# A change to a kernel

A Trainium2 kernel in raw Bass. Each change is traced through the code before it is run; then its result is given, and at the end why.

## The inputs

From the reference program:

~~~python
D_MODEL = 2048
BATCH = 1
SEQ = 512
DEPTH = 1
DEC_BATCH = 8
DEC_SEQ = 8
PAST_LEN = 512
PAGE_SIZE = 128
H_RET = 8
DK_RET = 128
DV_RET = 256
RET_CHUNK = 128
H_SB = 8
D_SB = 128
SB_BLOCK = 128
SB_BIAS_INIT = -8.0
ROPE_BASE = 10000.0
EPS_RMS = 1e-6
EPS_GN = 1e-5
W_RET_QK = H_RET * DK_RET
W_RET_V = H_RET * DV_RET
W_SB = H_SB * D_SB
SPLITS = (W_RET_QK, W_RET_QK, W_RET_V, W_RET_V, W_SB, W_SB, W_SB, W_SB, D_MODEL, D_MODEL)
IN_COLS = 2 * W_RET_QK + 2 * W_RET_V + 4 * W_SB + 2 * D_MODEL
kernel_name = 'retention_stickbreaking_gated_hybrid_step'
_drawn_inputs = setup_inputs
def setup_inputs(seed: int = 0) -> dict:
    key = jax.random.key(seed)
    ks = jax.random.split(key, 14)
    n_pages = PAST_LEN // PAGE_SIZE
    n_used = DEC_BATCH * n_pages
    n_pool = n_used + n_used // 4
    f32 = jnp.float32
    x_prompt = jax.random.normal(ks[0], (BATCH, SEQ, D_MODEL), f32)
    x_sample = jax.random.normal(ks[1], (DEC_BATCH, DEC_SEQ, D_MODEL), f32)
    state_ret = 0.5 * jax.random.normal(ks[2], (DEPTH, DEC_BATCH, H_RET, DK_RET, DV_RET), f32)
    cache_sb_k = jax.random.normal(ks[3], (DEPTH, n_pool, PAGE_SIZE, H_SB, D_SB), f32)
    cache_sb_v = jax.random.normal(ks[4], (DEPTH, n_pool, PAGE_SIZE, H_SB, D_SB), f32)
    page_table = jax.random.permutation(ks[5], n_pool)[:n_used].reshape(DEC_BATCH, n_pages).astype(jnp.int32)
    norm_gain = 1.0 + 0.01 * jax.random.normal(ks[6], (DEPTH, D_MODEL), f32)
    w_in = jax.random.normal(ks[7], (DEPTH, D_MODEL, IN_COLS), f32) * D_MODEL ** -0.5
    sb_bias = SB_BIAS_INIT + 0.1 * jax.random.normal(ks[13], (DEPTH, H_SB), f32)
    ret_gn_gain = 1.0 + 0.01 * jax.random.normal(ks[8], (DEPTH, W_RET_V), f32)
    w_ret_proj = jax.random.normal(ks[9], (DEPTH, W_RET_V, D_MODEL), f32) * W_RET_V ** -0.5
    w_sb_proj = jax.random.normal(ks[10], (DEPTH, W_SB, D_MODEL), f32) * W_SB ** -0.5
    w_out = jax.random.normal(ks[11], (DEPTH, D_MODEL, D_MODEL), f32) * D_MODEL ** -0.5
    final_norm_gain = 1.0 + 0.01 * jax.random.normal(ks[12], (D_MODEL,), f32)
    return {'x_prompt': x_prompt, 'x_sample': x_sample, 'state_ret': state_ret,
            'cache_sb_k': cache_sb_k, 'cache_sb_v': cache_sb_v, 'page_table': page_table,
            'norm_gain': norm_gain, 'w_in': w_in, 'sb_bias': sb_bias, 'ret_gn_gain': ret_gn_gain,
            'w_ret_proj': w_ret_proj, 'w_sb_proj': w_sb_proj, 'w_out': w_out,
            'final_norm_gain': final_norm_gain}
def setup_inputs(seed=0):
    import zlib
    import numpy as np
    out = dict(_drawn_inputs(seed))
    spreads = {}
    factors = {'cache_sb_k': 8.0,
     'cache_sb_v': 8.0,
     'norm_gain': 3.785,
     'sb_bias': 8.0,
     'ret_gn_gain': 8.0,
     'w_sb_proj': 8.0,
     'final_norm_gain': 5.807}
    for name, (base, spread) in spreads.items():
        noise = np.random.default_rng([zlib.crc32(name.encode()), seed]).standard_normal(out[name].shape)
        drawn = base * np.exp(spread * noise) if base else spread * noise
        out[name] = __import__('jax').numpy.asarray(drawn.astype(out[name].dtype))
    for name, factor in factors.items():
        out[name] = (out[name] * factor).astype(out[name].dtype)
    return out
~~~

## The kernel

This version passes the check below. Parts that the changes do not touch are left out, as marked.

~~~python
from contextlib import ExitStack
import numpy as np
import concourse.bass as bass
from concourse import mybir
F32 = mybir.dt.float32
F32R = mybir.dt.float32r
I32 = mybir.dt.int32
ALU = mybir.AluOpType
ACT = mybir.ActivationFunctionType
P = 128
D_MODEL = 2048
SEQ = 512
NB, TS = 8, 8
NS = NB * TS
T = SEQ + NS
# ... lines 16 to 21 left out
QK = 4
# ... lines 23 to 30 left out
ZS0, ZN0, ZW = 1280, 1536, 1600
# ... lines 32 to 49 left out
PER_C = per(4, dve0=1, dve1=1, mg_in0=48, mg_in1=48, mg_used=2, t_ready=2, rh_done=2, merged=2, t_made=4)
class Tally:
    def __init__(self, eng, sems):
        self.eng, self.sems, self.n, self.loop = eng, sems, {}, None
    def value(self, name):
# ... lines 55 to 57 left out
        i, first, each, _ = self.loop
        return i * each.get(name, 0) + (n - first * each.get(name, 0))
    def take(self, name, k=1):
        self.n[name] = self.n.get(name, 0) + k
        self.eng.wait_ge(self.sems[name], self.value(name))
# ... lines 63 to 77 left out
    def enter(self, i, first, each):
        self.loop = (i, first, each, dict(self.n))
    def leave(self, turns):
        _, _, each, before = self.loop
        for name, n in self.n.items():
            one = n - before.get(name, 0)
            assert one == (each.get(name, 0) if one else 0), (name, one, each.get(name, 0))
            self.n[name] = before.get(name, 0) + one * turns
        self.loop = None
def build(nc, x_prompt, x_sample, state_ret, cache_k, cache_v, page_table, norm_gain, w_in, sb_bias, gn_gain,
# ... lines 88 to 90 left out
    with ctx:
# ... lines 92 to 95 left out
        S = {n: ctx.enter_context(nc.semaphore(n)) for n in names}
# ... lines 97 to 104 left out
        XH, _ = sb("XH", [P, KT, T], F32R)
        XL, _ = sb("XL", [P, KT, T], F32R)
        t_at = top[0]
        TH, tl_at = sb("TH", [P, 3, 8, HALF], F32R)
        TL, _ = sb("TL", [P, 3, 8, HALF], F32R)
        raw_at = top[0]
        RAW, _ = sb("RAW", [P, 5, 8, P])
        HI, _ = sb("HI", [P, 3, 8, P], F32R)
        LO, _ = sb("LO", [P, 3, 8, P], F32R)
        IDENT, _ = sb("IDENT", [P, P])
        SBB, _ = sb("SBB", [P, H])
        BIAS, _ = sb("BIAS", [P, 1])
        PT, _ = sb("PT", [1, NB * PAGES], I32)
        SSQ, _ = sb("SSQ", [P, 8])
        RSTD, _ = sb("RSTD", [P, 8])
        ws = top[0]
        XN, _ = sb("XN", [P, 5, D_MODEL], at=t_at)
        JUNK, _ = sb("JUNK", [P, D_MODEL], at=raw_at + 2 * 4096)
        QK_, at = sb("QK_", [P, 2, T], at=ws)
        VG, at = sb("VG", [P, 2, T], at=at)
        KN, _ = sb("KN", [P, 5, P], at=at)
        GS_T, _ = sb("GS_T", [P, 2, T], at=at)
        LH, at = sb("LH", [P, ZS0], F32R, at=at)
        NGB, _ = sb("NGB", [P, D_MODEL], at=at)
        RLR, _ = sb("RLR", [P, 8, T], at=at)
        RLB, _ = sb("RLB", [P, 8, T], F32R, at=at)
        KV, at = sb("KV", [P, NB, 4 * P], at=at)
        UO, _ = sb("UO", [P, 2, P], at=at)
        OV, _ = sb("OV", [P, 2, P], at=at)
        ZQ, at = sb("ZQ", [P, 4 * P], at=at)
        RHB, _ = sb("RHB", [P, 8, T], F32R, at=at)
        T1R, _ = sb("T1R", [P, 8, HALF], at=at)
        NGR, _ = sb("NGR", [1, D_MODEL], at=at)
        ZZ, at = sb("ZZ", [P, ZW + 24], at=at)
        LO_, _ = sb("LO_", [P, ZS0], F32R, at=at)
        LL, at = sb("LL", [P, ZW], at=at)
        VN, at = sb("VN", [P, 5, P], at=at)
        QS, at = sb("QS", [P, NS + 24], at=at)
        MATSR, at = sb("MATSR", [P, 2, P], F32R, at=at)
        GG, at = sb("GG", [P, T], at=at)
        KEEP, at = sb("KEEP", [P, 2, NS], at=at)
# ... lines 146 to 148 left out
        TLR, _ = sb("TLR", [P, 3, 8, HALF], at=tl_at)
# ... lines 150 to 154 left out
        RTT, _ = sb("RTT", [P, 2, T], at=at)
# ... lines 156 to 159 left out
        RVT, _ = sb("RVT", [P, 2, T], at=at)
# ... lines 161 to 165 left out
        KD, _ = sb("KD", [P, 4, P], at=at + 1024)
        KS, _ = sb("KS", [NS, P], at=at)
        KSB, _ = sb("KSB", [P, 2, P], F32R, at=at + 4096)
# ... lines 169 to 194 left out
        GT, _ = sb("GT", [P, 2, T], at=t_at + 50688)
# ... lines 196 to 199 left out
        Z = [ctx.enter_context(nc.psum_tensor(f"Z{s}", [P, 512], F32)) for s in range(4)]
        def acc(s):
            return ACC[s][:, :, 0:HALF]
        def one(ap):
            return ap.rearrange("p (o n) -> p o n", o=1)
# ... lines 205 to 210 left out
        def x_part(kh, th, low=False):
# ... lines 212 to 219 left out
        def _(sp):
            t = Tally(sp, S)
            rot = [0]
            def weights(w, col, half):
                s = rot[0] % 2
                rot[0] += 1
                t.room(f"raw_free{s}")
                src = w[half * 1024:(half + 1) * 1024, bass.ds(col, P)].rearrange("(k p) n -> p k n", p=P)
                sp.dma_start(RAW[:, s], src).then_inc(S[f"raw_in{s}"], 16)
# ... lines 229 to 238 left out
            sp.dma_start(KEEP[:, :, :].rearrange("p a n -> p (a n)"), c_mats[:, 3, :]).then_inc(S["vecs"], 16)
            sp.dma_start(SBB[:], sb_bias[0:1, :].broadcast_to([P, H])).then_inc(S["vecs"], 16)
# ... lines 241 to 275 left out
            def pair(w, c1, c2):
                upper_blocks(w, c1, c2)
                lower_blocks(w, c1, c2)
# ... lines 279 to 285 left out
            def gates_out(dst, c, buf, s):
                t.take("sig_made")
                sp.dma_start(dst[c:c + 2].rearrange("c p n -> p c n"), buf[:, :, :]).then_inc(S[f"g_out{s}"], 16)
# ... lines 289 to 357 left out
            with sp.Fori(1, 4) as i:
# ... lines 359 to 362 left out
                t.leave(3)
# ... lines 364 to 395 left out
            for k in range(4, 8):
                pair(w_in[0], C_GS + 2 * k * P, C_GS + (2 * k + 1) * P)
# ... lines 398 to 407 left out
            pair(w_in[0], C_RQ, C_RK)
            gates_out(d_gs, 12, RQK, 0)
            pair(w_in[0], C_RV, C_RV + P)
            gates_out(d_gs, 14, RG, 1)
            pair(w_in[0], C_RG, C_RG + P)
            def head_loads(h, a):
                pair(w_in[0], C_RQ + h * P, C_RK + h * P)
# ... lines 415 to 419 left out
                pair(w_in[0], C_RV + h * DV, C_RV + h * DV + P)
                states_early(h - 1)
                pair(w_in[0], C_RG + h * DV, C_RG + h * DV + P)
# ... lines 423 to 430 left out
            with sp.Fori(2, H) as i:
                t.enter(i, 2, PER_RET)
                head_loads(i, i - 1)
                t.leave(H - 2)
            a = H - 1
            for k in range(8):
                pair(w_in[0], C_GR + 2 * k * P, C_GR + (2 * k + 1) * P)
# ... lines 438 to 455 left out
                    gates_out(d_gr, 2 * (k - 2), (RQK, RCS, RQK, RG, RQK, RG)[k - 2], k % 2)
                if k == 2:
                    states_late(a)
            t.past("lo_made", 5)
            weights(w_ret[0], 0, 0)
            t.past("lo_made", 6)
            weights(w_ret[0], 0, 1)
            t.skip("lo_made", 7)
            gates_out(d_gr, 12, RQK, 0)
# ... lines 465 to 488 stand in the diff
            block_of(w_out[0], P, 0, 3, "a21_in")
            couple(6)
            block_of(w_out[0], P, 1, 4, "a22_early")
            couple(7)
            def residual(c):
                cols = slice(c * P, (c + 1) * P)
                sp.dma_start(HH[:, 0:4, cols], x_prompt[0, :, cols].rearrange("(n p) d -> p n d", p=P))\
                    .then_inc(S[f"h_in{c % 4}"], 16)
                sp.dma_start(HH[0:NS, 4, cols], x_sample.rearrange("b t n -> (b t) n")[:, cols])\
# ... lines 498 to 502 left out
            def final_weight(k):
                if k >= 2:
                    sp.wait_ge(S["weighed"], k - 1)
                src = final_gain[2 * k * P:2 * (k + 1) * P].rearrange("(o n) -> o n", o=1).broadcast_to([P, 2 * P])
                sp.dma_start(F2[:, k % 2, :], src).then_inc(S[f"fg_in{k % 2}"], 16)
            for k in range(1, 8):
                upper_blocks(w_out[0], 2 * k * P, (2 * k + 1) * P)
                if k == 1:
                    sp.wait_ge(S["lows_made"], 23)
                    sp.wait_ge(S["mg_used"], KT)
# ... lines 513 to 535 left out
        def _(pe):
            t = Tally(pe, S)
            slot, group, unsaid = [0], [0], [None]
            def quarter(xh, xl, k0, first, last, to):
                s, a = slot[0] % 4, group[0] % 2
                slot[0] += 1
                if first:
                    t.room(f"acc_read{a}")
                t.take(f"w_full{s}")
                for k in range(QK):
                    for w, x in ((HI, xh), (HI, xl), (LO, xh)):
                        for half in range(2):
                            mm = pe.matmul(ACC[a][:, half, 0:HALF], w[:, s // 2, s % 2 * QK + k, :],
                                           x[:, k0 + k, half * HALF:(half + 1) * HALF],
                                           start=first and k == 0 and w is HI and x is xh,
# ... lines 551 to 605 left out
            OPER = [(x_part(0, 0), x_part(0, 0, True)), (TH[:, 0], TL[:, 0]), (TH[:, 1], TL[:, 1]),
# ... lines 607 to 636 left out
            def pair(after, oper=OPER, hook=None):
                for n in range(7):
                    product(n, oper, hook)
                    after(n)
                t.skip("hi_made", 7)
                t.skip("lo_made", 7)
                t.skip("comb", 7)
                t.skip("p1_copied")
# ... lines 645 to 666 left out
            def suffix(j, col, later):
                n = BLK[j][1]
                for jj in (j, *later):
                    oo, m = BLK[jj]
                    for part in (LH, LO_):
                        mm = pe.matmul(Z[2][:, col + n - m:col + n], MATSR[:, 0 if jj == j else 1, :],
                                       part[:, oo:oo + m], start=jj == j and part is LH,
                                       stop=jj == (j, *later)[-1] and part is LO_)
                return mm
            def sb_attention(q):
# ... lines 677 to 706 left out
                if q == 4:
                    t.skip("l_ready", 3)
                    t.take("lh_done", 3)
# ... lines 710 to 722 left out
                if q == 7:
                    group_back()
                if q == 9:
                    t.take("a_ready", 3)
                    t.take("vn", 2)
                    t.room("z_read2")
                    for j, (o, n) in enumerate(BLK):
                        mm = pe.matmul(Z[2][:, SEQ - n:SEQ], VN[:, j, :], ZZ[:, o:o + n], start=j == 0, stop=j == 3)
                    mm.then_inc(S["z_dve2"], 1)
                if q == 9:
# ... lines 733 to 750 stand in the diff
                    t.room("z_read3")
                    for g in range(2):
                        for c in range(PAGES + 1):
                            for j in range(4):
                                b = 4 * g + j
                                if c == 0:
                                    t.take(f"v_in{b}", 64)
                                a0 = (ZS0 + c * NS if c < PAGES else ZN0) + b * TS
                                mm = pe.matmul(Z[3][32 * j:32 * j + 32, g * P:(g + 1) * P], ZZ[:, a0:a0 + 32],
# ... lines 760 to 776 left out
            def sb_head(first, new):
                for u in range(2):
                    def after(n):
                        if first and u == 0 and n in (0, 2):
                            pe.wait_ge(S["lows_made"], 3 + n // 2)
                        if first and u == 0 and n == 1:
# ... lines 783 to 787 left out
                    pair(after)
            def nothing(n):
# ... lines 790 to 798 left out
            with pe.Fori(2, H) as i:
                t.enter(i, 2, PER_SB)
                sb_head(False, True)
                t.leave(H - 2)
            sb_head(False, False)
            pair(nothing)
# ... lines 805 to 812 left out
            with pe.Fori(1, 4) as i:
                t.enter(i, 1, PER_PSB)
                for p in range(4):
                    unit(RHB, RLB, 0, "act", units=1)
                t.leave(3)
# ... lines 818 to 913 left out
            def head(attend):
                for u in range(3):
                    def after(n):
# ... lines 917 to 969 left out
            for p in range(1, 7):
                def after(n):
# ... lines 972 to 1015 left out
        def _(act):
            t = Tally(act, S)
            splits = [0]
            def split():
# ... lines 1020 to 1025 left out
                act.activation(HI[:, s // 2, s % 2 * QK:(s % 2 + 1) * QK, :], RAW[:, r, (n % 2) * QK:(n % 2 + 1) * QK, :],
                               ACT.Copy).then_inc(S[f"hi_full{s}"], 1)
            act.preload_act_table_set("natural_log_exp_and_others")
            for n in range(6):
# ... lines 1030 to 1039 left out
                if n == 0:
                    act.wait_ge(S["consts"], 32)
                    act.activation(MATSR[:, :, :], UO[:, :, :], ACT.Copy).then_inc(S["mats_r"], 1)
# ... lines 1043 to 1055 left out
            def hi(n, first=False, pos=None):
# ... lines 1057 to 1065 left out
                if first and n in (1, 2):
# ... lines 1067 to 1070 left out
                act.activation(HI[:, SLOT[pos]], RAW[:, SRC[n]], ACT.Copy).then_inc(S["hi_made"], 1)
            def pair(dst, ready, after, first=False, made=0):
                for n in range(7):
                    if n >= made:
                        hi(n, first)
                    if n == 3:
                        ready()
                        t.past("prod", 1)
                        act.activation(dst[:, 0, 0:HALF], BANK[0], ACT.Copy).then_inc(S["p1_copied"], 1)
                    after(n)
                t.skip("prod", 7)
                t.skip("sum_made", 4)
                t.skip("comb", 7)
# ... lines 1084 to 1098 left out
            def evacuate(s, dst):
                t.take(f"acc_act{s}")
                act.activation(two(dst), acc(s), ACT.Copy).then_inc(S["h0_ev"], 1)
                act.drain().then_inc(S[f"acc_read{s}"], 1)
            def softplus(lo, hi_, parts):
                act.activation(LL[:, lo:hi_], ZZ[:, lo:hi_], ACT.Abs)
                act.drain()
                act.activation(LL[:, lo:hi_], LL[:, lo:hi_], ACT.Exp, scale=-1.0)
                act.drain()
                act.activation(LL[:, lo:hi_], LL[:, lo:hi_], ACT.Ln, bias=1.0).then_inc(S["w_ln"], parts)
            def even_keys(b):
                t.take("z_act0")
                act.activation(KV[:, b, :], Z[0][:, :], ACT.Copy).then_inc(S["z_read0"], 1)
            def query_logits(copy):
                t.take("z_act3")
                act.activation(ZQ[:, :], Z[3][:, :], ACT.Copy).then_inc(S["zq_ready"], 1)
                act.drain().then_inc(S["z_read3"], 1)
            def logits_back(g):
                t.take("z_act3")
                act.activation(ZZ[:, ZS0:ZN0].rearrange("p (c b t) -> p c b t", c=PAGES, b=NB)
# ... lines 1119 to 1122 left out
            def weights_of(j):
                o, n = SEG[j]
                t.take("x_ready")
                act.activation(ZZ[:, o:o + n], ZZ[:, o:o + n], ACT.Exp).then_inc(S["a_ready"], 1)
            def sb_attention(n, a):
                if n == 2:
                    act.activation(BIAS[:, 0:1], SBB[:, bass.ds(a, 1)], ACT.Copy)
                    act.drain()
                    for g, (o, m) in enumerate(SEG):
                        t.take(f"z_act{g}")
                        act.activation(ZZ[:, o:o + m], Z[g][:, 0:m], ACT.Identity, scale=SCALE, bias=BIAS[:, 0:1])
                        act.drain().then_inc(S[f"z_read{g}"], 1)
                    t.take("z_act3")
                    act.activation(ZZ[0:NS, ZN0:ZW], Z[3][0:NS, 0:NS], ACT.Identity, scale=SCALE,
                                   bias=BIAS[0:NS, 0:1])
                    act.activation(QS[:, 0:NS], QK_[:, 0, SEQ:T], ACT.Copy).then_inc(S["qs"], 1)
                    act.drain().then_inc(S["z_read3"], 1)
                if n == 3:
                    softplus(0, ZS0, 3)
                    even_keys(0)
                if n == 4:
                    even_keys(2)
                    t.take("k_out", 32)
                    for o, m in SEG:
                        t.take("l_ready")
                        act.activation(LH[:, o:o + m], LL[:, o:o + m], ACT.Copy).then_inc(S["lh_done"], 1)
# ... lines 1149 to 1156 left out
                    act.activation(GG[:, :], GG[:, :], ACT.Ln, bias=1.0).then_inc(S["ln_made"], 1)
                if n == 6:
                    even_keys(4)
                    logits_back(0)
                if n == 7:
                    even_keys(6)
                    weights_of(0)
                if n == 8:
                    query_logits(1)
                    weights_of(1)
# ... lines 1167 to 1176 stand in the diff
                    act.activation(ZZ[0:NS, ZN0:ZW], ZZ[0:NS, ZN0:ZW], ACT.Exp).then_inc(S["a_ready"], 1)
            def new_keys():
                t.take("z_act0")
                act.activation(KN[:, 0:4, :], Z[0][:, :].rearrange("p (n d) -> p n d", n=4), ACT.Copy)\
                    .then_inc(S["kn"], 1)
                act.drain().then_inc(S["z_read0"], 1)
            def x_high(to, raw, k):
                act.wait_ge(S["t_raw"], k)
# ... lines 1185 to 1193 stand in the diff
                        sb_attention(7 * u + n, a)
                        if new and 7 * u + n == 10:
# ... lines 1196 to 1202 stand in the diff
                if q == 7:
                    x_high(TH[:, 1], TLR[:, 1], 2)
                    evacuate(1, QK_[:, 1, :])
                if q == 8:
                    x_high(TH[:, 0], TLR[:, 0], 3)
                if q == 10:
                    x_high(TH[:, 2], TLR[:, 2], 4)
                    new_keys()
                if q == 11:
                    evacuate(0, VG[:, 0, :])
# ... lines 1213 to 1224 left out
            with act.Fori(2, H) as i:
                t.enter(i, 2, PER_SB)
                sb_head(i - 1, True)
                t.leave(H - 2)
# ... lines 1229 to 1231 left out
            def branch_high(k):
                act.activation(RHB[:, k:k + 2, :], RLR[:, k:k + 2, :], ACT.Copy).then_inc(S["rh_done"], 1)
# ... lines 1234 to 1240 left out
            pair(QK_, first_out, beside_third)
# ... lines 1242 to 1250 left out
            for k in range(16):
# ... lines 1252 to 1263 left out
                act.activation(two(MO[:, s, :]), acc(s), ACT.Copy).then_inc(S["m_ready"], 1)
                act.drain().then_inc(S[f"acc_read{s}"], 1)
            def rstd(lo, hi_):
# ... lines 1267 to 1270 left out
                act.activation(NM5[:, lo:hi_], MV[:, lo:hi_, 0], ACT.Copy, scale=-1.0)
                act.drain()
                for c in range(lo, hi_):
                    act.activation(NM5[:, c:c + 1], NM5[:, c:c + 1], ACT.Copy, scale=RS5[:, c:c + 1])
# ... lines 1275 to 1281 left out
            def keys_by_sample(j):
                for k in range(2):
                    m = T_KS + 2 * j + k
                    ins = act.activation(KMB[:, :, j % 2, k, :], KSB[:, :, :].bitcast(F32), ACT.Copy,
                                         scale=TAB[:, m:m + 1])
                ins.then_inc(S["km"], 1)
# ... lines 1288 to 1302 left out
            def ret_new(n):
                if n == 8:
                    t.past("comb", 0)
                    t.settle()
                    for a, b in ((0, 64), (64, 0)):
                        ins = act.activation(RTT[b:b + 64, :, :], RQK[a:a + 64, :, :], ACT.Copy)
                    ins.then_inc(S["swapped"], 1)
                if n == 17:
                    for g, z in ((0, 2), (1, 1)):
                        t.take(f"z_act{z}")
                        act.activation(RVN[:, 0:4, g * P:(g + 1) * P], Z[z][:, :].rearrange("p (n d) -> p n d", n=4),
                                       ACT.Copy).then_inc(S["rvn"], 1)
# ... lines 1315 to 1326 left out
            def head(a):
                for u, dst in enumerate((RQK, RVT, RG)):
# ... lines 1329 to 1337 left out
                    def after(n):
# ... lines 1339 to 1348 left out
            for k in range(3, 8):
# ... lines 1350 to 1356 left out
                def after(n):
# ... lines 1358 to 1365 left out
            for u in range(8):
# ... lines 1367 to 1375 left out
                def after(n):
# ... lines 1377 to 1383 left out
            def r_high(k):
                act.activation(XH[:, k:k + 2, :], RRAW[:, k:k + 2, :], ACT.Copy).then_inc(S["rh_done"], 1)
# ... lines 1386 to 1415 left out
            def late_high(c0):
                t.take("t_ready")
                act.activation(MQH[:, 1:3, bass.ds(c0, 1), :].rearrange("p a k n -> p a (k n)"), two(MGI[:, 1, 0, :]),
                               ACT.Copy).then_inc(S["rh_done"], 1)
            def t_high(j, lo_, hi_, raws):
                act.wait_ge(S["t_made"], raws)
                act.activation(TTH[:, j, lo_:hi_, :], TRAW[:, j, lo_:hi_, :], ACT.Copy).then_inc(S["rh_done"], 1)
# ... lines 1423 to 1453 left out
            def scaled(n):
                act.activation(HH[:, n, :], HH[:, n, :], ACT.Copy, scale=RSTD[:, n:n + 1]).then_inc(S["y_act"], 1)
            for p in range(7):
                def after(n):
# ... lines 1458 to 1460 left out
                def ready():
                    if p == 0:
                        act.wait_ge(S["mg_used"], KT)
                pair((YA, YB)[p % 2], ready, after, p == 0, 4 if p == 0 else 0)
            for pos, n in enumerate(LAST):
                hi(n, False, pos)
                if pos == 2:
                    t.past("prod", 1)
                    act.activation(YB[:, 0, 0:HALF], BANK[0], ACT.Copy).then_inc(S["p1_copied"], 1)
# ... lines 1470 to 1483 left out
        def _(dve):
            t = Tally(dve, S)
            splits = [0]
            def split():
# ... lines 1488 to 1491 left out
                part = slice(s % 2 * QK, (s % 2 + 1) * QK)
                dve.tensor_tensor(LO[:, s // 2, part, :], RAW[:, r, (n % 2) * QK:(n % 2 + 1) * QK, :],
                                  HI[:, s // 2, part, :].bitcast(F32), ALU.subtract).then_inc(S[f"w_full{s}"], 1)
                if n % 2:
                    dve.drain().then_inc(S[f"raw_free{r}"], 1)
            def scale_rows(n):
                rows = P if n < 4 else NS
                dve.wait_ge(S["rs0"], n + 1)
                dve.scalar_tensor_tensor(XN[0:rows, n, :], XN[0:rows, n, :], RSTD[0:rows, n:n + 1], NGB[0:rows, :],
                                         ALU.mult, ALU.mult).then_inc(S["xs_ready"], 1)
            def scale_half(a):
                dve.wait_ge(S["rs0"], 1)
                part = slice(a * 1024, (a + 1) * 1024)
                dve.scalar_tensor_tensor(XN[:, 0, part], XN[:, 0, part], RSTD[:, 0:1], NGB[:, part],
                                         ALU.mult, ALU.mult).then_inc(S["xs_ready"], 1)
# ... lines 1507 to 1514 left out
            for n in range(5):
# ... lines 1516 to 1518 left out
                for g in range(4):
                    dve.wait_ge(S["xh_done"], 4 * n + g + 1)
                    xc = slice(n * P, n * P + rows)
                    dve.tensor_tensor(XL[:, 4 * g:4 * g + 4, xc],
                                      Z[g][:, :].rearrange("p (k n) -> p k n", k=4)[:, :, 0:rows],
                                      XH[:, 4 * g:4 * g + 4, xc].bitcast(F32), ALU.subtract).then_inc(S["xl_done"], 1)
# ... lines 1525 to 1534 left out
            def finish(dst):
                t.past("prod", -1)
                dve.tensor_tensor(dst[:, 1, 0:HALF], dst[:, 1, 0:HALF], BANK[2], ALU.add).then_inc(S["comb"], 1)
                t.past("prod", 0)
                dve.tensor_tensor(dst[:, 0, HALF:T], dst[:, 0, HALF:T], BANK[3], ALU.add).then_inc(S["comb"], 1)
                dve.drain()
            def sums(early=False):
# ... lines 1542 to 1550 left out
                dve.tensor_tensor(RAW[:, 4], RAW[:, 4 if early else 0], RAW[:, 3], ALU.subtract)
                dve.drain().then_inc(S["sum_made"], 1)
                dve.tensor_tensor(RAW[:, 2], RAW[:, 4], RAW[:, 2], ALU.add).then_inc(S["sum_made"], 1)
            def pair(dst, last, after, made=0):
                if made == 0:
                    lo(0)
                    sums()
                if last is not None:
                    finish(last)
                after(0)
                if made < 3:
                    lo(1)
                after(1)
                if made < 3:
                    lo(2)
                t.take("a12_in", 16)
                dve.tensor_tensor(RAW[:, 4], RAW[:, 1], RAW[:, 4], ALU.subtract).then_inc(S["sum_made"], 1)
                after(2)
                if made < 4:
                    lo(3)
                t.take("p1_copied")
                t.past("prod", 2)
                dve.tensor_tensor(dst[:, 0, HALF:T], dst[:, 0, 0:HALF], BANK[1], ALU.add).then_inc(S["comb"], 1)
                dve.drain()
                after(3)
                lo(4)
                t.past("prod", 3)
                dve.tensor_tensor(dst[:, 1, 0:HALF], dst[:, 0, HALF:T], BANK[2], ALU.add).then_inc(S["comb"], 1)
                dve.drain()
                after(4)
                lo(5)
                t.past("prod", 4)
                dve.tensor_tensor(dst[:, 1, HALF:T], dst[:, 1, 0:HALF], BANK[3], ALU.add).then_inc(S["comb"], 1)
                dve.tensor_tensor(dst[:, 0, HALF:T], dst[:, 0, HALF:T], BANK[3], ALU.add).then_inc(S["comb"], 1)
                after(5)
                lo(6)
                t.past("prod", 5)
                dve.tensor_tensor(dst[:, 0, 0:HALF], dst[:, 0, 0:HALF], BANK[0], ALU.add).then_inc(S["comb"], 1)
                after(6)
                t.skip("hi_made", 7)
                t.skip("prod", 7)
            def argument(to, temp, x):
                t.take("ln_made")
                dve.scalar_tensor_tensor(to[:, :, :], x[:, :, :], 0.0, temp[:, :, :], ALU.min, ALU.subtract)\
# ... lines 1595 to 1599 left out
            def rebuild(to, kh, th):
                dve.tensor_tensor(to, x_part(kh, th).bitcast(F32), x_part(kh, th, True).bitcast(F32), ALU.add)
                dve.drain()
            def x_difference(to, a, b):
                dve.tensor_tensor(to, a, b, ALU.subtract)
                dve.drain().then_inc(S["t_raw"], 1)
            def x_low(to, raw, high):
                t.take("rh_done")
                dve.tensor_tensor(to, raw, high.bitcast(F32), ALU.subtract).then_inc(S["lows_made"], 1)
# ... lines 1609 to 1611 left out
            def log_keep(lo, hi):
                t.take("w_ln")
                dve.scalar_tensor_tensor(LL[:, lo:hi], ZZ[:, lo:hi], 0.0, LL[:, lo:hi], ALU.max, ALU.add)\
                    .then_inc(S["l_raw"], 1)
            def low(dst, src, hi):
                t.take("rh_done")
                dve.tensor_tensor(dst, src, hi.bitcast(F32), ALU.subtract)
            def less_later(j):
                o, n = SEG[j]
                t.take("z_dve2")
                dve.tensor_tensor(ZZ[:, o:o + n], ZZ[:, o:o + n], Z[2][:, 0:n], ALU.subtract).then_inc(S["x_raw"], 1)
# ... lines 1623 to 1635 left out
            def sb_attention(n):
# ... lines 1637 to 1643 left out
                    odd_keys(5)
                    less_later(0)
                if n == 6:
                    odd_keys(7)
                    less_later(1)
                if n == 7:
                    t.take("ln_made")
                    dve.scalar_tensor_tensor(GG[:, :], VG[:, 1, :], 0.0, GG[:, :], ALU.min, ALU.subtract)\
                        .then_inc(S["gate_raw"], 1)
                if n == 8:
# ... lines 1654 to 1674 stand in the diff
                    t.take("z_dve2")
                    dve.tensor_tensor(GG[:, 0:SEQ], Z[2][:, :], GG[:, 0:SEQ], ALU.mult)
                    dve.drain().then_inc(S["z_read2"], 1)
                if n == 12:
                    t.take("z_dve3")
                    dve.tensor_copy(OV[:, :, :], Z[3][:, 0:256].rearrange("p (g d) -> p g d", g=2))\
                        .then_inc(S["o_ev"], 1)
                    dve.drain().then_inc(S["z_read3"], 1)
                if n == 13:
                    t.take("z_dve3")
                    by_sample = "p (b t) -> p b t"
                    dve.tensor_tensor(GG[:, SEQ:T].rearrange(by_sample, b=NB),
                                      Z[3][:, 0:256].rearrange("p (b s) -> p b s", b=NB)[:, :, 0:TS],
                                      GG[:, SEQ:T].rearrange(by_sample, b=NB), ALU.mult).then_inc(S["br"], 1)
                    dve.drain().then_inc(S["z_read3"], 1)
            def sb_head(new, first=False):
                for u, dst in enumerate((QK_, VG)):
                    def after(n):
# ... lines 1693 to 1697 left out
                    pair(dst, None if first and u == 0 else (VG, QK_)[u], after, 1 if first and u == 0 else 0)
# ... lines 1699 to 1730 left out
            dve.memset(ZZ[:, ZN0:ZW + 24], 0.0).then_inc(S["zz_set"], 1)
            dve.drain()
            sb_head(True, True)
            with dve.Fori(2, H) as i:
                t.enter(i, 2, PER_SB)
                sb_head(True)
                t.leave(H - 2)
            sb_head(False)
            def branch_low(k):
                t.take("rh_done")
                dve.tensor_tensor(RLB[:, k:k + 2, :], RLR[:, k:k + 2, :], RHB[:, k:k + 2, :].bitcast(F32), ALU.subtract)\
# ... lines 1742 to 1747 left out
            pair(QK_, VG, beside_third)
# ... lines 1749 to 1762 left out
            def silu_parts(n):
                if n == 4:
                    argument(RT, RT, RG)
                if n == 6:
                    t.take("gain_in", 16)
                    t.take("sig_made")
                    for g in range(2):
                        dve.scalar_tensor_tensor(RG[:, g, :], RG[:, g, :], GN2[:, g:g + 1], RT[:, g, :], ALU.mult, ALU.mult)
                    dve.drain().then_inc(S["gain_used"], 1)
            def prompt_states():
# ... lines 1773 to 1775 left out
                dve.scalar_tensor_tensor(SP_[:, 1, :], SP_[:, 0, :], TAB[:, T_GC:T_GC + 1], Z[1][:, DV:2 * DV],
                                         ALU.mult, ALU.add)
# ... lines 1778 to 1782 left out
                dve.scalar_tensor_tensor(SP_[:, 3, :], SP_[:, 2, :], TAB[:, T_GC:T_GC + 1], Z[2][:, DV:2 * DV],
                                         ALU.mult, ALU.add).then_inc(S["s_ready"], 1)
                dve.drain().then_inc(S["z_read2"], 1)
            def normalise(lo_, hi_, zb):
# ... lines 1787 to 1789 left out
                for c in range(lo_, hi_):
                    ins = dve.bn_aggr(MV[:, c, :], STAT[:, c, :])
                ins.then_inc(S["stat"], 1)
# ... lines 1793 to 1805 left out
            def gated_samples():
                t.take("z_dve3")
                for g in range(2):
# ... lines 1809 to 1812 left out
                    ins = dve.tensor_tensor(RT[:, g, SEQ:T].rearrange(pairs, k=2, t=TS), by_token,
                                            RG[:, g, SEQ:T].rearrange(pairs, k=2, t=TS), ALU.mult)
                ins.then_inc(S["r_ready"], 1)
# ... lines 1816 to 1841 left out
            def rotary(part):
# ... lines 1843 to 1848 left out
                if part == 2:
                    dve.tensor_tensor(RQK[:, :, :], RQK[:, :, :], RTT[:, :, :], ALU.add).then_inc(S["rot"], 1)
# ... lines 1851 to 1878 left out
            def head(a):
                for u, dst in enumerate((RQK, RVT, RG)):
                    def after(n):
# ... lines 1882 to 1889 left out
            for k in range(3, 8):
                def after(n):
# ... lines 1892 to 1900 left out
            for u in range(8):
                def after(n):
# ... lines 1903 to 1936 left out
            def operand(j, i):
                if j == 2:
                    ins = dve.tensor_tensor(raw(2, i), quarter_of(0, 1), quarter_of(0, 0), ALU.subtract)
                if j == 0:
                    ins = dve.tensor_tensor(raw(0, i), quarter_of(1, 1), raw(2, i), ALU.subtract)
                if j == 1:
                    ins = dve.tensor_tensor(raw(1, i), quarter_of(1, 1), quarter_of(0, 1), ALU.subtract)
                if j == 3:
                    ins = dve.tensor_tensor(raw(3, i), quarter_of(1, 0), raw(0, i), ALU.subtract)
                ins.then_inc(S["t_made"], 1)
                dve.drain()
            def early_low(i):
                t.take("rh_done")
                dve.tensor_tensor(MQL[:, 0, bass.ds(i, 1), :], quarter_of(0, 0), MQH[:, 0, bass.ds(i, 1), :].bitcast(F32),
                                  ALU.subtract).then_inc(S["merged"], 1)
            def late_low(i):
                t.take("rh_done")
                dve.tensor_tensor(MQL[:, 1:3, bass.ds(i, 1), :].rearrange("p a k n -> p a (k n)"), two(MGI[:, 1, 0, :]),
                                  MQH[:, 1:3, bass.ds(i, 1), :].rearrange("p a k n -> p a (k n)").bitcast(F32),
                                  ALU.subtract).then_inc(S["merged"], 1)
                dve.drain().then_inc(S["mg_used"], 2)
# ... lines 1958 to 1978 left out
            def t_low(j, lo_, hi_):
                t.take("rh_done")
                dve.tensor_tensor(TTL[:, j, lo_:hi_, :], TRAW[:, j, lo_:hi_, :], TTH[:, j, lo_:hi_, :].bitcast(F32),
                                  ALU.subtract).then_inc(S["lows_made"], 1)
# ... lines 1983 to 2007 left out
            def add(c, s):
# ... lines 2009 to 2015 left out
                dve.tensor_tensor(cols, cols, Z[2 + s][0:NS, 0:P], ALU.add).then_inc(S["h_sum"], 1)
                dve.drain().then_inc(S[f"z_read{2 + s}"], 1)
            def weigh(k, lo_, hi_):
# ... lines 2019 to 2023 left out
                ins = dve.tensor_tensor(cols, cols, one(F2[:, k % 2, :]).broadcast_to([P, m - lo_, 2 * P]), ALU.mult)
                if hi_ == 5:
                    cols = HH[0:NS, 4, 2 * k * P:2 * (k + 1) * P]
                    ins = dve.tensor_tensor(cols, cols, F2[0:NS, k % 2, :], ALU.mult)
                ins.then_inc(S["weighed"], 1)
            dve.memset(SQ[:, :, :], 0.0)
            dve.drain()
            for p in range(7):
                def after(n):
# ... lines 2033 to 2052 left out
            def last_sum(to, a, b, done):
                t.past("prod", done)
                dve.tensor_tensor(to, a, b, ALU.add).then_inc(S["comb"], 1)
# ... lines 2056 to 2063 left out
            dve.tensor_tensor(RAW[:, 4], RAW[:, 1], RAW[:, 4], ALU.subtract).then_inc(S["sum_made"], 1)
# ... lines 2065 to 2102 left out
        def _(pool):
# ... lines 2104 to 2108 left out
            def mask(buf, fill, raw, ready, g):
                t.take(raw)
                t.settle()
                for o in ((0,), (512,), (896, 1152))[g]:
                    ins = causal(buf, o, fill)
                ins.then_inc(S[ready], 1)
# ... lines 2115 to 2204 left out
~~~

## The check

Each version is built for the chip and then run in the instruction-level simulator with its race detector on. The run must end, and the outputs must be finite and agree with the reference within bounds. A version can fail by a data race, a semaphore race, a deadlock, NaN or inf, wrong values, a read of memory that it has not written, or a refusal by the build. The simulator fills memory that was never written with NaN and refuses most reads of bytes that still belong to an earlier tile.

## Change 1, to the kernel above

~~~diff
--- before.py
+++ after.py
@@ -465,24 +465,31 @@
             def merge_in(c, s):
                 for k, src in enumerate((d_gr, d_gs, d_m)):
                     sp.dma_start(MGI[:, s, k, :], src[c]).then_inc(S[f"mg_in{s}"], 16)
+            def merges(i):
+                for k in range(2):
+                    t.take("mg_used")
+                    merge_in(i + 8 * k, k)
             weights(w_ret[0], 8 * P, 0)
             sp.wait_ge(S["g_out0"], 16 * 8)
             merge_in(0, 0)
             weights(w_ret[0], 8 * P, 1)
+            weights(w_ret[0], P, 0)
             gates_out(d_gr, 14, RG, 1)
             sp.wait_ge(S["g_out1"], 16 * 8)
             merge_in(8, 1)
+            weights(w_ret[0], P, 1)
+            weights(w_ret[0], 9 * P, 0)
+            weights(w_ret[0], 9 * P, 1)
+            merges(1)
             def couple(i):
                 for k in range(2):
                     weights(w_ret[0], (i + 8 * k) * P, 0)
                     weights(w_ret[0], (i + 8 * k) * P, 1)
-                for k in range(2):
-                    t.take("mg_used")
-                    merge_in(i + 8 * k, k)
-            with sp.Fori(1, 4) as i:
-                t.enter(i, 1, PER_C)
+                merges(i)
+            with sp.Fori(2, 4) as i:
+                t.enter(i, 2, PER_C)
                 couple(i)
-                t.leave(3)
+                t.leave(2)
             couple(4)
             block_of(w_out[0], 0, 0, 2, "a11_in")
             couple(5)
@@ -733,18 +740,9 @@
                     t.take("ls_low")
                     t.skip("lh_done")
                     t.room("z_read3")
-                    for low in range(2):
-                        part = LO_[:, low * 320:(low + 1) * 320]
-                        pe.matmul(Z[3][:, 0:256], MATSR[:, 0, :], part[:, 0:256], start=low == 0, stop=False)
-                        for c in (3, 2, 1):
-                            pe.matmul(Z[3][:, 0:c * NS].rearrange("p (o n) -> p o n", o=c), MATSR[:, 1, :],
-                                      one(part[:, c * NS:(c + 1) * NS]).broadcast_to([P, c, NS]), start=False, stop=False)
-                        pe.matmul(Z[3][:, 0:256].rearrange("p (o n) -> p o n", o=4), MATSR[0:NS, 1, :],
-                                  one(part[0:NS, 256:320]).broadcast_to([NS, 4, NS]), start=False, stop=low == 1)
-                    for low in range(2):
-                        part = LO_[:, low * 320:(low + 1) * 320]
-                        mm = pe.matmul(Z[3][0:NS, 256:256 + NS], MATSR[0:NS, 0, 0:NS], part[0:NS, 256:320],
-                                       start=low == 0, stop=low == 1)
+                    for m, part in ((0, 0), (1, 0), (1, 512), (0, 512)):
+                        mm = pe.matmul(Z[3][:, 64 * m:320], MATSR[:, m, :], LO_[:, part + 192 * (1 - m):part + 512 - 256 * m],
+                                       start=m == 0 and part == 0, stop=m == 0 and part == 512)
                     mm.then_inc(S["z_dve3"], 1)
                 if q == 11:
                     t.take("a_ready")
@@ -1167,10 +1165,12 @@
                     t.take("gate_raw")
                     act.activation(GG[:, :], GG[:, :], ACT.Exp).then_inc(S["sig_made"], 1)
                 if n == 9:
-                    weights_of(2)
                     logits_back(1)
                     act.drain()
                     softplus(ZS0, ZW, 1)
+                    weights_of(2)
+                    t.take("s_masked")
+                    act.activation(LO_[:, 512:1024], LL[:, 0:512], ACT.Copy).then_inc(S["lh_done"], 1)
                 if n == 11:
                     t.take("s_masked")
                     act.activation(ZZ[:, ZS0:ZN0], ZZ[:, ZS0:ZN0], ACT.Exp)
@@ -1185,9 +1185,6 @@
                 act.activation(to, raw, ACT.Copy).then_inc(S["rh_done"], 1)
             def nothing():
                 pass
-            def sample_high():
-                t.take("s_masked")
-                act.activation(LO_[:, 0:320], LL[:, ZS0:ZW], ACT.Copy).then_inc(S["lh_done"], 1)
             def sb_head(a, new, first=False):
                 for u, dst in enumerate((QK_, VG)):
                     def after(n):
@@ -1196,7 +1193,7 @@
                             new_keys()
                         if not new and u == 1:
                             gate_parts(n, QK_, GS_T, QK_)
-                    pair(dst, (nothing, sample_high)[u], after, first and u == 0, 1 if first and u == 0 else 0)
+                    pair(dst, nothing, after, first and u == 0, 1 if first and u == 0 else 0)
             for q in range(16):
                 if q == 3:
                     evacuate(0, QK_[:, 0, :])
@@ -1654,21 +1651,26 @@
                     less_later(2)
                 if n == 9:
                     t.take("w_ln")
-                    dve.scalar_tensor_tensor(LL[:, ZS0:ZW], ZZ[:, ZS0:ZW], 0.0, LL[:, ZS0:ZW], ALU.max, ALU.add)
+                    dve.scalar_tensor_tensor(LL[:, 256:512], ZZ[:, ZS0:ZN0], 0.0, LL[:, ZS0:ZN0], ALU.max, ALU.add)
+                    dve.scalar_tensor_tensor(LL[:, 192:256], ZZ[:, ZN0:ZW], 0.0, LL[:, ZN0:ZW], ALU.max, ALU.add)
                     dve.drain()
-                    dve.tensor_tensor(LL[0:NS, ZN0:ZW], LL[0:NS, ZN0:ZW], KEEP[0:NS, 0, :], ALU.mult)\
-                        .then_inc(S["s_masked"], 1)
+                    dve.tensor_tensor(LL[:, 192:256], LL[:, 192:256], KEEP[:, 0, :], ALU.mult)
+                    for c in (2, 1, 0):
+                        dve.drain()
+                        ins = dve.tensor_tensor(LL[:, c * NS:(c + 1) * NS], LL[:, 320 + c * NS:320 + (c + 1) * NS],
+                                                LL[:, (c + 1) * NS:(c + 2) * NS], ALU.add)
+                    ins.then_inc(S["s_masked"], 1)
                     t.take("sig_made")
                     dve.tensor_tensor(GG[:, :], GG[:, :], VG[:, 1, :], ALU.mult)
                     dve.drain()
                     t.skip("lh_done", 3)
                     t.take("lh_done")
-                    dve.tensor_tensor(LO_[:, 320:640], LL[:, ZS0:ZW], LO_[:, 0:320].bitcast(F32), ALU.subtract)\
+                    dve.tensor_tensor(LO_[:, 0:512], LL[:, 0:512], LO_[:, 512:1024].bitcast(F32), ALU.subtract)\
                         .then_inc(S["ls_low"], 1)
                 if n == 10:
                     t.take("z_dve3")
-                    dve.tensor_tensor(ZZ[:, ZS0:ZN0], ZZ[:, ZS0:ZN0], Z[3][:, 0:256], ALU.subtract)
-                    dve.tensor_tensor(ZZ[0:NS, ZN0:ZW], ZZ[0:NS, ZN0:ZW], Z[3][0:NS, 256:256 + NS], ALU.subtract)
+                    dve.tensor_tensor(ZZ[:, ZS0:ZN0], ZZ[:, ZS0:ZN0], Z[3][:, 64:320], ALU.subtract)
+                    dve.tensor_tensor(ZZ[0:NS, ZN0:ZW], ZZ[0:NS, ZN0:ZW], Z[3][0:NS, 0:NS], ALU.subtract)
                     dve.drain().then_inc(S["z_read3"], 1)
                     dve.tensor_tensor(ZZ[0:NS, ZN0:ZW], ZZ[0:NS, ZN0:ZW], KEEP[0:NS, 1, :], ALU.min)\
                         .then_inc(S["s_masked"], 1)
~~~

### Trace

1. Hunks in order.
- SP: `merges(i)` is factored out. The weight loads for column blocks 1 and 9 leave the loop, `weights(w_ret[0], P, 0)` goes before `gates_out(d_gr, 14, RG, 1)`, and the loop becomes `Fori(2, 4)` with `t.enter(i, 2, PER_C)` and `leave(2)`. It touches RAW slots 0/1, MGI, `raw_free*` and `mg_used`.
- PE, q == 9: ten matmuls into Z[3] become four, reading LO_[:, 0:1024].
- ACT, n == 9: `weights_of(2)` goes after softplus. A copy LL[:, 0:512] to LO_[:, 512:1024] joins it, and `sample_high` is removed from `ready`.
- DVE, n == 9: logs go to LL[:, 192:512], running sums to LL[:, 0:192], lows to LO_[:, 0:512].
- DVE, n == 10: the Z[3] columns read change.

2. SP weight order. Before, after (0,0) and (0,1): 8P/0, 8P/1, P/0, P/1, 9P/0, 9P/1, then the couple 1 merges. After: the same sequence. `rot` gives slots 1,0,1,0,1,0, and the loop body still makes four calls, so parity holds across trips.

3. Can SP block at the moved `weights(P, 0)` before the gate store that others need? It waits until 8P/0 has been split out of RAW slot 1. The 8P/0 quarters feed group 1, on the second accumulator, so they need no merge. A merge of c = 8 needs group 1 finished, which comes after the 8P/0 split. `merge_in(0, 0)` is already issued. Nothing that frees 8P/0 needs `mg_in1`, so no cycle appears. The ACT and DVE lines of that phase are partly left out.

4. Tally numbers for `mg_used`. Outside the loop `merges(1)` waits for 1 and 2. Inside, n = 3 and first = 2 give i*2 + 3 - 4: 3 at i = 2 and 5 at i = 3; the second take gives 4 and 6. `leave(2)` leaves n = 2 + 2*2 = 6, as 3*2 did. `couple(4)` waits for 7. The counts agree.

5. Memory of LO_ and LL. `LO_, _ = sb(..., at=at)` discards its end, and `LL, at = sb(..., at=at)` starts at the same address, so LO_[:, x] and LL[:, x] are the same bytes. Does the new layout destroy itself? Sources are LL[:, 1280:1600]; logs go to 192:512 and sums to 0:192. The ACT high copy reads 0:512 and writes 512:1024, disjoint. The DVE low reads 0:512 and 512:1024 and writes 0:512 element on element, in place. Nothing is lost, and 1024 is under LO_'s 1280.

6. Are prompt lows in these bytes still being read by PE? The suffix matmuls read LO_. DVE runs `less_later(2)` at n == 8, the fourth wait on `z_dve2` in a head, before n == 9. The Trainium skill's TensorE page says matmuls complete in program order, so all suffix reads are over. ACT's write into 512:1024 follows `s_masked`, which DVE issues later still. ACT's own prompt reads of LL (n == 4) precede `w_ln`, which DVE takes.

7. The DVE sums. LL[256:512] holds pages 0 to 3, LL[192:256] the new keys. c = 2: LL[128:192] = LL[448:512] (page 3) + LL[192:256]. c = 1: LL[64:128] = page 2 at 384:448 + LL[128:192]. c = 0: LL[0:64] = page 1 at 320:384 + LL[64:128]. Thus LL[64c:64c+64] is everything later than page c, for c = 0 to 3. Is each read after its write ordered? The skill's VectorE page warns that same-engine program order is not enough; a `dve.drain()` stands before the KEEP product and before each sum, so each producer has finished. `s_masked` sits on the last sum, behind those drains.

8. The matmuls. (0,0): out 0:320, rhs LO_[192:512], 320 columns. (1,0): out 64:320, rhs 0:256. (1,512): out 64:320, rhs 512:768. (0,512): out 0:320, rhs 704:1024. Widths match. Columns 0:64 get the triangular matrix on new keys; 64:320 get triangular on the page plus matrix 1 on the later sum, low and high. Matrix 1 is what `suffix` uses for later blocks, as before. The start covers columns 0:320, so the PSUM bits are set for every later add; 320 fp32 fit a bank.

9. DVE n == 10 subtracts Z[3][:, 64:320] from the pages and Z[3][0:NS, 0:NS] from the new keys. This matches step 8.

10. Rows 64 to 127 of the new-key block now enter with K = 128. ZZ there is 0 from `dve.memset(ZZ[:, ZN0:ZW + 24], 0.0)`, and visible writes to that block cover 0:NS only. So LL there is ln 2, finite. The product uses `KEEP[:, 0, :]` on all 128 rows, and KEEP is loaded on all partitions from `c_mats[:, 3, :]`. The sum is right only if those rows of the mask are 0. The table's construction is left out; a same-sample mask over 64 rows has no member at row 64 or above, so zero is the natural content. This stays open as the main value risk.

11. ACT at n == 9 now waits for `s_masked` before hi(10). Cycle? DVE's `s_masked` needs `w_ln`, issued by ACT before that wait. DVE gets there through lo(9), whose hi(9) is made earlier, and through `z_dve2` from PE before its q == 9 waits. PE's `a_ready` 3 comes from `weights_of(2)`, ahead of ACT's wait. No cycle.

12. Does moving `weights_of(2)` behind `logits_back(1)` block PE? `logits_back(1)` needs the second transposition back on PE. `ls_low` (taken at q == 9) already depended on it through softplus, and the lines between the `a_ready` take and the `ls_low` take hold no such transposition. It therefore precedes the `a_ready` wait, and PE reaches it freely.

13. Counts: ACT takes `s_masked` at 9 and 11, two per head as before. `lh_done` gets 3 + 1 per head; DVE skips 3 and takes the fourth. `sample_high` ran in every head and its replacement does too. `x_ready` and `a_ready` keep their order.

14. LO_ is F32R, written by ACT and DVE as F32R. PE waits for `ls_low`, which follows DVE's take of `lh_done`, so both halves have landed. In the next head ACT overwrites LL at n == 3, after its n == 11 wait on `s_masked` from DVE, which followed `z_dve3`; PE's reads are done.

15. Weighing: ordering closes everywhere visible. The riskiest new access is the DVE overwrite of LL[:, 192:512] over prompt lows, closed by `t.take("z_dve2")` in `less_later(2)`. The residual doubt is wrong values from mask rows 64 to 127, with the moved SP wait behind it. The forecast is a pass.

Verdict before the run: it passes the check (chance of passing: 86 in 100).

### Result

The version passed the check.

## Why change 1 passed

A near version read memory that it had not written, or went out of bounds:

~~~text
RuntimeError: Attempt to read data for sbuf tensor LL_81 (id: 38) accessed memory that's potentially conflicting with
  - LO__80 (line 103, 
~~~

From that version to this one:

~~~diff
--- before.py
+++ after.py
@@ -1171,5 +1171,5 @@
                     weights_of(2)
                     t.take("s_masked")
-                    act.activation(LO_[:, 0:512], LL[:, 0:512], ACT.Copy).then_inc(S["lh_done"], 1)
+                    act.activation(LO_[:, 512:1024], LL[:, 0:512], ACT.Copy).then_inc(S["lh_done"], 1)
                 if n == 11:
                     t.take("s_masked")
@@ -1666,5 +1666,5 @@
                     t.skip("lh_done", 3)
                     t.take("lh_done")
-                    dve.tensor_tensor(LO_[:, 512:1024], LL[:, 0:512], LO_[:, 0:512].bitcast(F32), ALU.subtract)\
+                    dve.tensor_tensor(LO_[:, 0:512], LL[:, 0:512], LO_[:, 512:1024].bitcast(F32), ALU.subtract)\
                         .then_inc(S["ls_low"], 1)
                 if n == 10:
~~~

`LO_` and `LL` start at the same address, since `LO_, _ = sb("LO_", ..., at=at)` throws its end away. The change stages sample logs and their sums in `LL[:, 0:512]` and splits them into a rounded high and a remainder, both in `LO_`. The split needs the original until the remainder has been computed.

Two lines keep it. ACT writes the high to `LO_[:, 512:1024]`, clear of the source. DVE then reads `LL[:, 0:512]` and that high, and writes `LO_[:, 0:512]` over the source, element on element, as the last use of the original.

The near version had ACT copy `LL[:, 0:512]` into `LO_[:, 0:512]`, the same bytes. The next reader of `LL[:, 0:512]` is DVE's subtract. The printed message does not name the instruction, but it names `LL_81` as the tensor read and `LO__80` as the conflicting one, and the two lines that differ leave this read as the one that fits. By the code, DVE would have subtracted the rounded value from itself and got a zero low part; that was not run.

The message reports a read through one tensor that conflicts with an overlapping one. Together with the check's refusal of bytes that belong to another tile, and with the repair, it fits this rule: the simulator refuses most reads through one tensor of bytes last written through an overlapping one. The four matmuls match the swapped halves, because they sum both and add in either order.

On a chip. No chip run of this version is shown, and a pass in the simulator leaves that open.

The trace in hindsight. The forecast was right. Step 5 decided it: the copy "reads 0:512 and writes 512:1024, disjoint", then the low goes in place. It did not name the check on a tensor's ownership of bytes.

Step 1 is false in "ten matmuls into Z[3] become four": the first removed loop issues 5 per pass, 10 in all, and the second adds 2, so 12 become four.

Step 3's "8P/0 quarters feed group 1" and its freedom from a cycle rested partly on left-out lines. Step 12 did not see the second transposition, but it derived its place soundly: the earlier version passed with `ls_low` depending on it, and the printed lines between the two takes do not hold it. Step 10 guessed the mask rows 64 to 127. The pass settles, for the simulator, that no deadlock arises and that those rows do no visible harm.

To carry over. When a split into high and low parts is staged in a tensor that shares bytes with its source, check that the high part lands outside the source and that only the last reader of the source overwrites it.
